# Mixed recurrent, attention and pooling layer with gated feed-forward network

A Trainium2 kernel in Tile, and a series of changes to it. Each change is traced through the code, then its result is given.

The kernel splits fp32 weights and activations into a rounded high part and a low part, and forms products from three matmuls, with the square-like products arranged as seven block products. TensorE accumulates in the PSUM pools, ScalarE and VectorE split, scale and evacuate, and DMAs keep intermediate q, k, v, gate and recurrence results in DRAM tiles. Side work such as the recurrence of each LRU chunk and the normalisation of k and q's sums of squares is queued in `bg` and run from the front by `tick` between matmuls. Tiles share slots by tag: "b", "c", "t" and "w" in `ap0`, "m" in `mp`, weights in `wp`. From `pin.append(PIN)` until `pin.clear()`, ScalarE and VectorE work run from `bg` through `act` and `dve` is kept in program order.

## The inputs

The reference program's inputs, by name, type and shape:

~~~text
x: float32 [1, 512, 1024]
norm_mix: float32 [1, 1024]
w_in: float32 [1, 1024, 8192]
b_gate: float32 [1, 3072]
w_pool: float32 [1, 4, 256, 256]
pool_scale: float32 [1, 1024]
conv_w: float32 [1, 4, 1024]
conv_b: float32 [1, 1024]
w_rg: float32 [1, 16, 64, 64]
b_rg: float32 [1, 1024]
w_ig: float32 [1, 16, 64, 64]
b_ig: float32 [1, 1024]
lru_lambda: float32 [1, 1024]
q_norm: float32 [1, 128]
k_norm: float32 [1, 128]
w_branch: float32 [1, 3, 1024, 1024]
w_out: float32 [1, 1024, 1024]
norm_ffn: float32 [1, 1024]
w_ffn_gate: float32 [1, 1024, 2816]
w_ffn_up: float32 [1, 1024, 2816]
w_ffn_down: float32 [1, 2816, 1024]
~~~

## The kernel

This version passes the check below. Parts that the changes do not touch are left out, as marked.

~~~python
from contextlib import ExitStack
import concourse.bass as bass
import concourse.tile as tile
from concourse import mybir
from concourse.masks import make_identity
from concourse._compat import with_exitstack
F32 = mybir.dt.float32
F32R = mybir.dt.float32r
BF16 = mybir.dt.bfloat16
AF = mybir.ActivationFunctionType
ALU = mybir.AluOpType
AX = mybir.AxisListType
PSUM = bass.MemoryType.PSUM
P = 128
S = 512
D = 1024
KT = D // P
NS = S // P
DFF = 2816
NF = DFF // P
EPS = 1e-6
HD = 128
QSCALE = float(HD) ** -0.5
EARLY = 300
PIN = 1
MANY = 20
WARM = 11
GBUFS = 28
KD = 8
H = S // 2
AHEAD = 200
PAD = 25
OFF = 16
STEPS = (0, 4, 8, 12)
NAW, NAT, NAB, NAC = 8, 8, 9, 7
NSP = 42
NLD = 12
BT0 = 33
PERIOD = 5
VEC_SIZES = [
# ... lines 41 to 43 left out
VOFF = {}
# ... lines 45 to 48 left out
NV = _o
ZSEG = {3: (0, 0, 512), 0: (1, 0, 128), 2: (1, 128, 384), 1: (2, 0, 256)}
ZORDER = ((3,), (0, 2), (1,))
ZW = (512, 512, 256)
WTSEG = {0: (0, 0, 0), 1: (1, 0, 1), 3: (2, 0, 2), 2: (2, 256, 2)}
WTW = (512, 384, 512)
@with_exitstack
def layer_kernel(ctx: ExitStack, tc: tile.TileContext, x, xt, vecs, w_in, w_qkv7, w_gate7, w_pool, w_rg, w_ig,
# ... lines 57 to 59 left out
    def kept(f):
        def run(*a, **k):
            i = f(*a, **k)
            return tc.keep_in_program_order(i) if pins else i
        return run
    class Kept:
        def __getattr__(self, n):
            return kept(getattr(nc.vector, n))
    act = kept(nc.scalar.activation)
    dve = Kept()
    cst = ctx.enter_context(tc.tile_pool(name="cst", bufs=1))
    mp = ctx.enter_context(tc.tile_pool(name="mp", bufs=4))
    wp = ctx.enter_context(tc.tile_pool(name="wp", bufs=3))
    late = ctx.enter_context(ExitStack())
    hstack = ctx.enter_context(ExitStack())
    hp = hstack.enter_context(tc.tile_pool(name="hp", bufs=1, side="right"))
    dr = ctx.enter_context(tc.tile_pool(name="dr", bufs=1, space=bass.MemoryType.DRAM))
    pools = {}
    def b4(shape, name, tag="b", dt=F32):
        bufs = {"w": NAW, "t": NAT, "b": NAB, "c": NAC}[tag]
        return pools["ap0"].tile([P] + shape, dt, tag=tag, name=name, bufs=bufs)
    specs = []
    def cols(ap, k0, nk, c0, nc_):
        return ap[k0 * P:(k0 + nk) * P, c0:c0 + nc_].rearrange("(k p) c -> p k c", p=P)
    def halves(t):
        return [t[:, 0:2, :], t[:, 2:4, :]]
    def weight_tiles(nh, nl, o=0):
        return [wp.tile([P, 1024 + 128], F32R, tag=tag, name=n)[:, o:o + 1024]
                for tag, n in (("whi", nh), ("wlo", nl))]
    def split_w(raw, shape, n, o=0):
        hi, lo = weight_tiles("whi" + n, "wlo" + n, o)
        if len(shape) == 3:
            hi, lo = (t.rearrange("p (a b) -> p a b", a=shape[1]) for t in (hi, lo))
        else:
            hi, lo = (t.rearrange("p (a b c) -> p a b c", a=shape[1], b=shape[2]) for t in (hi, lo))
        with tc.high_priority(60):
            act(hi, raw, AF.Copy)
            dve.tensor_tensor(lo, raw, hi.bitcast(F32), ALU.subtract)
        return hi, lo
    def add_direct(key, src, a, b):
        def make(n):
            raw = wp.tile([P, a, b], F32, tag="raw", name="raw" + n)
            nc.sync.dma_start(raw, src)
            return split_w(raw, [P, a, b], n)
        specs.append((key, make))
    def add_chunk256(key, ap, c0):
        add_direct(key + (0,), cols(ap, 0, 4, c0, 256), 4, 256)
        add_direct(key + (1,), cols(ap, 4, 4, c0, 256), 4, 256)
    def add_gate(br, c):
        add_chunk256(("gate", br, c), w_in, 5120 + br * 1024 + c * 256)
    def add_branch(br, c):
        add_chunk256(("br", br, c), w_branch[br], c * 256)
    def add_pool(g):
        add_chunk256(("pool", g), w_in, g * 256)
    def add_lru(c):
        add_chunk256(("lru", c), w_in, 1024 + c * 256)
    ORDER = ("11", "12", "S2", "S1", "S3", "S4", "22")
    WITH = {"11": "11", "12": "21", "S2": "T2", "S1": "T1", "S3": "T3", "S4": "22", "22": "T4"}
    CH = {"11": 0, "12": 0, "21": 1, "22": 1}
    KH = {"11": 0, "12": 1, "21": 0, "22": 1}
    VKQ = (2, 0, 1)
    BRANCHES = (1, 0, 2)
    POOL = (1, 0, 3, 2)
    GATES7 = ((1, 1), (2, 0), (2, 1))
    UNITS = [(t, 2, (2, 512)) for t in VKQ] + [(3 + n, 1, (2, 4, P)) for n in range(len(GATES7))]
    qraw = {}
    def seven_src(u, nm, i):
        if u < 3:
            return w_qkv7[u, CH[nm], KH[nm], i]
        br, cc = GATES7[u - 3]
        return w_gate7[2 * (br - 1) + cc, CH[nm], KH[nm]]
    def seven_load(n, nms):
        if n >= len(UNITS):
            return
        u, pieces, shape = UNITS[n]
        for nm in nms:
            for i in range(pieces):
                qraw[u, nm, i] = r = b4(list(shape), f"qw{u}{nm}{i}", "w")
                nc.sync.dma_start(r, seven_src(u, nm, i))
                if nm == "21":
                    nc.gpsimd.dma_start(r, seven_src(u, "22", i), accum_op=ALU.add)
    def sum_s2(u, i):
        qraw[u, "S2", i] = r = b4(list(UNITS[u if u >= 3 else VKQ.index(u)][2]), f"qs{u}{i}")
        src = qraw[u, "11", i]
        tc.keep_in_program_order(dve.tensor_tensor(r, qraw[u, "21", i], src, ALU.add))
        nc.gpsimd.dma_start(src, seven_src(u, "21", i), accum_op=ALU.add)
    def add_seven(un, nm, i):
        u, pieces, shape = UNITS[un]
        last = i == pieces - 1
        def make(n):
            if nm == "S4":
                r = qraw[u, "12", i]
                dve.tensor_tensor(r, r, qraw[u, "S2", i], ALU.add)
            src = qraw[u, {"S1": "21", "S3": "11", "S4": "12"}.get(nm, nm), i]
            o = 0
            if u >= 3:
                o = goffs.pop(0) if goffs else OFF
            parts = split_w(src, [P] + list(shape), n, o)
            if nm == "11" and un >= 3:
                sum_s2(u, i)
            if last:
                if un < 3:
                    seven_load(un + 1, {"S1": ("21",), "S3": ("11",), "S4": ("12",), "22": ("22",)}.get(nm, ()))
                elif un < len(UNITS) - 1:
                    seven_load(un + 1, {"11": ("21", "11"), "12": ("12",), "S2": ("22",)}.get(nm, ()))
            return parts
        specs.append((("seven", u, nm, i), make))
    goffs = list(STEPS)
    def add_then(f):
        specs[-1] = (specs[-1][0], lambda n, make=specs[-1][1]: (make(n), f())[0])
    for n in range(4):
        add_direct(("first", n), cols(w_in, 2 * n, 2, 5120, 512), 2, 512)
    for c in range(2, 4):
        add_gate(0, c)
    add_lru(0)
    add_lru(1)
    add_gate(1, 0)
    add_lru(2)
    add_gate(1, 1)
    add_then(lambda: seven_load(0, ("21", "11", "12", "22")))
    for n, (u, pieces, _) in enumerate(UNITS):
        for nm in ORDER:
            for i in range(pieces):
                add_seven(n, nm, i)
        if n == 0:
            add_lru(3)
    for c in POOL:
        add_pool(c)
    for br in BRANCHES[:2]:
        for c in range(4):
            add_branch(br, c)
    BORDER = ((0, "11"), (0, "S1"), (1, "S1"), (0, "S2"), (0, "12"), (0, "S3"), (1, "11"),
              (0, "S4"), (1, "S2"), (0, "22"), (1, "12"), (1, "S4"), (1, "S3"), (1, "22"))
    BY, BX = {}, {}
    BNEXT = {"11": ("21", BY), "S1": ("11", BX), "S2": ("12", BX)}
    boffs = list(STEPS)
    def bsrc(u, nm):
        return w_br7[u, CH[nm], KH[nm]]
    def add_branch7(u, nm):
        def make(n):
            if nm in ("12", "22"):
                t = wp.tile([P, 2, 4, P], F32, tag="raw", name="raw" + n)
# ... lines 202 to 228 left out
    def weights(*key):
        while key not in ready:
            emit_next()
        while len(ready) < 3 and state["i"] < state["stop"]:
            emit_next()
        return ready.pop(key)
    def mm3(ps, lh, ll, rh, rl, start, stop, skip=False):
        nc.tensor.matmul(ps, lh, rh, start=start, stop=False, skip_group_check=skip)
        nc.tensor.matmul(ps, lh, rl, start=False, stop=False, skip_group_check=skip)
        nc.tensor.matmul(ps, ll, rh, start=False, stop=stop, skip_group_check=skip)
# ... lines 239 to 246 left out
    vt = cst.tile([P, NV], F32, tag="vt", name="vt")
    def vcol(name, i=0):
        o = VOFF[name] + i
        return vt[:, o:o + 1]
    cst.tile([P, PAD], F32, tag="pad", name="pad")
    warm = cst.tile([P, S], BF16, tag="warm", name="warm")
    dve.memset(warm, 1.0)
    idn = cst.tile([P, P], F32, tag="idn", name="idn")
    make_identity(nc, idn)
    ones = cst.tile([P, P], F32, tag="ones", name="ones")
    nc.gpsimd.memset(ones, 1.0)
    mhalf = cst.tile([P, 32], F32, tag="mhalf", name="mhalf")
    nc.gpsimd.memset(mhalf, -0.5)
    def rsqrt(y, ms, n, sfx, t=None, eng=dve):
        if t is None:
            t = cst.tile([P] + list(n), F32, tag="rsq" + sfx[0], name="rsq" + sfx, bufs=2)
        e = mhalf[:, 0:n[0]] if len(n) == 1 else mhalf[:, 0:8].rearrange("p (a b) -> p a b", a=2)
        nc.gpsimd.tensor_tensor(t, ms, e, ALU.pow)
        eng.tensor_tensor(y, t, t, ALU.mult)
        eng.tensor_tensor(y, y, ms, ALU.mult)
        eng.tensor_scalar(y, y, -0.5, 1.5, ALU.mult, ALU.add)
        eng.tensor_tensor(y, y, t, ALU.mult)
    merged = []
    pairs = []
    bg = []
    abg = []
    pin = []
    def nothing():
        pass
    def tick(n=1):
        for _ in range(n):
            if abg:
                abg.pop(0)()
            for _ in range(1 + (len(bg) > MANY and "many" in state)):
                if bg:
                    was = list(pins)
                    pins.extend(pin)
                    bg.pop(0)()
                    pins[:] = was
    def half_chunk(pss, key, half, rhs, nticks, lo_last=False):
        wh, wl = weights(*key, half)
        if lo_last:
            for lo in range(2):
                for j in range(2):
                    for k in range(4 * half, 4 * half + 4):
                        for w, r in (((wl, 0),) if lo else ((wh, 0), (wh, 1))):
                            nc.tensor.matmul(pss[j], w[:, k % 4, j * P:(j + 1) * P], rhs[k][r],
                                             start=k == 0 and not lo and r == 0,
                                             stop=k == KT - 1 and bool(lo))
            return
        for j in range(2):
# ... lines 298 to 303 left out
    def chunk_psum(key, pool, pair=False):
        nm = "ps_" + "_".join(map(str, key))
        if pool is None:
            return [pmm.tile([P, S], F32, tag="mm", name=nm + f"_{j}") for j in range(2)]
        t = pool.tile([P, 2, S], F32, tag="mm", name=nm)
        return t if pair else [t[:, j, :] for j in range(2)]
    def chan_chunk(key, rhs, nticks=0, pool=None, pair=False):
        pss = chunk_psum(key, pool, pair)
        for half in range(2):
            half_chunk(pss if type(pss) is list else [pss[:, j, :] for j in range(2)], key, half, rhs,
                       nticks)
        return pss
    def merge(br, c, pss, gts):
        for j in range(2):
            if br == BRANCHES[0]:
                if j == 0:
                    pair = mp.tile([P, 2, S], F32, tag="m", name=f"m{c}")
# ... lines 321 to 328 left out
    qd = {(t, i): dr.tile([S, 512], F32, tag=f"qd{t}{i}", name=f"qd{t}{i}")
          for t in range(3) for i in range(2)}
    gd = {(br, c): dr.tile([2 * P, S], F32, tag=f"gd{br}{c}", name=f"gd{br}{c}")
          for br in range(2) for c in range(4)}
    gd7 = {(g, j): dr.tile([P, 2, S], F32, tag=f"gd7{g[0]}{g[1]}{j}", name=f"gd7{g[0]}{g[1]}{j}")
           for g in GATES7 for j in range(2)}
    yd = [[dr.tile([P, 4, S], F32R, tag=f"yd{p_}{i}", name=f"yd{p_}{i}") for i in range(2)]
          for p_ in "hl"]
    HH = [hp.tile([P, 4, S], F32R, tag=f"HH{i}", name=f"HH{i}") for i in range(2)]
    HL = [hp.tile([P, 4, S], F32R, tag=f"HL{i}", name=f"HL{i}") for i in range(2)]
    hn = [(HH[k // 4][:, k % 4, :], HL[k // 4][:, k % 4, :]) for k in range(KT)]
    qrs = cst.tile([P, 2, 4, 8], F32, tag="qrs", name="qrs")
    qss = cst.tile([P, 4, 8], F32, tag="qss", name="qss")
    invpos = cst.tile([P, 16], F32, tag="invpos", name="invpos")
    qg = cst.tile([P, 1], F32, tag="qg", name="qg")
    cpos = cst.tile([P, 8], F32, tag="cpos", name="cpos")
    cneg = cst.tile([P, 8], F32, tag="cneg", name="cneg")
    with ExitStack() as first:
        ap0 = first.enter_context(tc.tile_pool(name="ap0", bufs=1))
        pools["ap0"] = ap0
        pb = first.enter_context(tc.tile_pool(name="pb", bufs=4, space=PSUM))
        def w4(shape, name, dt=F32):
            return b4(shape, name, "w", dt)
        def t4(shape, name, dt=F32):
            return b4(shape, name, "t", dt)
        wps = pb.tile([P, 2, S], F32, tag="mm", name="warm_ps")
# ... lines 355 to 359 left out
        def load_xt(k):
            nc.sync.dma_start(xts[k], xt[k * P:(k + 1) * P, :])
# ... lines 362 to 369 left out
        raw0 = wp.tile([P, 2, 512], F32, tag="raw", name="raw0")
# ... lines 371 to 393 left out
        rx = cst.tile([P, NS], F32, tag="rx", name="rx")
        rbt = b4([2, S], "rb")
        rb = rbt[:, 0, :]
        def input_rms():
            ssq = cst.tile([P, NS, 2], F32, tag="ssqa", name="ssqa")
            ms = cst.tile([P, NS], F32, tag="msa", name="msa")
# ... lines 400 to 407 left out
        def rms_broadcast():
            ps = pb.tile([P, 2, S], F32, tag="mm", name="rbps")[:, 0, :]
# ... lines 410 to 416 left out
        BT = {}
        BQ = {(i, j): (HH[i][:, :, j * H:(j + 1) * H], HL[i][:, :, j * H:(j + 1) * H])
# ... lines 419 to 430 left out
        def hblk(i, j):
            return [hf[2 * i + n][:, :, j * H:(j + 1) * H] for n in range(2)]
        def diff_h(nm, a, sign, b):
            BT[nm] = mp.tile([P, 4, H], F32, tag="m", name=f"h{nm}")
# ... lines 435 to 439 left out
        def split_t(nm):
            h, l = t4([4, H], f"h{nm}h", F32R), t4([4, H], f"h{nm}l", F32R)
            act(h, BT[nm], AF.Copy)
            dve.tensor_tensor(l, BT[nm], h.bitcast(F32), ALU.subtract)
            BQ[nm] = h, l
        def prepare_t():
            return [lambda: diff_h("T1", lambda: hblk(0, 0), 1, lambda: hblk(0, 1)),
                    lambda: diff_h("T2", lambda: halves(BT["T1"]), -1, lambda: hblk(1, 1)),
                    lambda: diff_h("T3", lambda: hblk(1, 1), 1, lambda: hblk(0, 1)),
                    lambda: diff_h("T4", lambda: halves(BT["T2"]), -1, lambda: hblk(1, 0)),
                    lambda: split_t("T2"), lambda: split_t("T1"), lambda: split_t("T3"), lambda: split_t("T4")]
        def lru_constants():
            dve.tensor_scalar(qg, vcol("q_norm"), QSCALE, None, ALU.mult)
            lam = vt[:, VOFF["lru_lambda"]:VOFF["lru_lambda"] + 8]
            lt = [cst.tile([P, 8], F32, tag=f"lt{i}", name=f"lt{i}") for i in range(5)]
# ... lines 455 to 482 left out
        LH = (slice(0, 64), slice(64, 128))
        bigx = cst.tile([P, 8], F32, tag="bigx", name="bigx")
        def load_lru_weights():
            raw = wp.tile([P, 8, P], F32, tag="raw", name="rawl")
# ... lines 487 to 498 left out
        def state_tile(c, name):
            return mp.tile([P, 2, S], F32, tag="m", name=name) if c else b4([2, S], name)
        def lru_chunk(c):
            pair = chan_chunk(("lru", c), hn, 1, pb, True)
            u, xc = pair, b4([2, S], f"xc{c}", "c")
            with tc.high_priority(EARLY):
                for j in range(2):
                    dve.tensor_scalar(xc[:, j, :], pair[:, j, :], vcol("conv_w", 24 + 2 * c + j),
                                      vcol("conv_b", 2 * c + j), ALU.mult, ALU.add)
            st = lru[c] = {"xc": xc}
            def conv(ds=(1, 2, 3)):
                for d in ds:
                    for j in range(2):
                        dve.scalar_tensor_tensor(xc[:, j, d:], u[:, j, 0:S - d],
                                                 vcol("conv_w", 8 * (3 - d) + 2 * c + j),
                                                 xc[:, j, d:], ALU.mult, ALU.add)
            def split():
                st["h"], st["l"] = b4([2, S], f"xch{c}", "c", F32R), b4([2, S], f"xcl{c}", "c", F32R)
                dve.tensor_copy(st["h"], xc)
                dve.tensor_tensor(st["l"], xc, st["h"].bitcast(F32), ALU.subtract)
                st["r"], st["i"] = state_tile(c, f"lr{c}"), state_tile(c, f"li{c}")
            def gates(j):
                ct = 2 * c + j
                ps = pb.tile([P, 2, S], F32, tag="mm", name=f"lg{c}{j}")
                for n, (w, x_) in enumerate((("h", "h"), ("h", "l"), ("l", "h"))):
                    for two in range(2):
                        q = LH[two]
                        nc.tensor.matmul(ps[:, two, :], lw[w][q, ct, :], st[x_][q, j, :],
                                         start=n == 0, stop=n == 2)
                for two in range(2):
                    q, o = LH[two], LH[1 - two]
                    act(st["r"][q, j, :], ps[q, two, :], AF.Sigmoid, bias=vcol("b_rg", ct)[q, :])
                    act(st["i"][q, j, :], ps[o, two, :], AF.Sigmoid, bias=bigx[o, ct:ct + 1])
            def tanh():
                st["t"] = xc
                dve.tensor_tensor(st["i"], st["i"], xc, ALU.mult)
                for j in range(2):
                    ct = 2 * c + j
                    act(st["t"][:, j, :], st["r"][:, j, :], AF.Tanh, scale=cpos[:, ct:ct + 1])
            def early(f):
                with tc.high_priority(EARLY):
                    f()
            def both():
                gates(0)
                gates(1)
            if c >= 2:
                return [lambda d=d: conv((d,)) for d in range(1, 4)], split, both, tanh
            return lambda: early(conv), lambda: early(split), both, tanh
        def lru_exp(cs):
            for c in cs:
                for j in range(2):
                    r = lru[c]["r"][:, j, :]
                    ct = 2 * c + j
                    e = act(r, r, AF.Exp, scale=cneg[:, ct:ct + 1])
                    if c >= 2:
                        tc.keep_in_program_order(e)
            for c in cs:
                lru[c]["s"] = b4([2, S], f"ls{c}", "c")
                e = act(lru[c]["s"], lru[c]["t"], AF.Sqrt)
                if c >= 2:
                    tc.keep_in_program_order(e)
        def lru_decay(c):
            e, t = lru[c]["r"], lru[c]["t"]
            dve.scalar_tensor_tensor(t, e, 1.0, t, ALU.add, ALU.mult)
            if c < 2:
                dve.tensor_scalar(t, t, -1.0, 1.0, ALU.mult, ALU.add)
            else:
                act(t, t, AF.Identity, scale=-1.0, bias=1.0)
        def lru_input(c):
            e, s_ = lru[c]["r"], lru[c]["s"]
            dve.scalar_tensor_tensor(s_, e, 1.0, s_, ALU.add, ALU.mult)
            dve.tensor_tensor(s_, s_, lru[c]["i"], ALU.mult)
        def lru_scan(c):
            t, s_ = lru[c]["t"], lru[c]["s"]
            h = lru[c]["i"]
            for j in range(2):
                dve.tensor_tensor_scan(h[:, j, :], t[:, j, :], s_[:, j, :], 0.0, ALU.mult, ALU.add)
            lru[c] = h, t
        def lru_high(c):
            y, t = lru[c]
            act(t.bitcast(F32R), y, AF.Copy)
        def lru_store(c):
            y, t = lru.pop(c)
            h, l = t.bitcast(F32R), y.bitcast(F32R)
            dve.tensor_tensor(l, y, h.bitcast(F32), ALU.subtract)
            for d, t in zip(yd, (h, l)):
                nc.gpsimd.dma_start(d[c // 2][:, 2 * (c % 2):2 * (c % 2) + 2, :], t)
        lru = {}
        pss = [chunk_psum(("gate", 0, c), pb) for c in range(2)]
        for k in range(KT):
            if k % 2 == 0:
                wh, wl = weights("first", k // 2)
            for w, x_ in ((wh, 0), (wl, 0), (wh, 1)):
                for n in range(4):
                    nc.tensor.matmul(pss[n // 2][n % 2], w[:, k % 2, n * P:(n + 1) * P], hu[k][x_],
                                     start=k == 0 and w is wh and x_ == 0,
                                     stop=k == KT - 1 and x_ == 1)
            if k == 3:
                input_rms()
        bg.append(rms_broadcast)
        bg.extend([lambda n=n: norm_h(n) for n in range(4)])
        bg[2:2] = [lambda: gate_store(0, 0, pss[0], False)]
        bg[4:4] = [lambda: gate_store(0, 1, pss[1], False)]
        pss.append(chan_chunk(("gate", 0, 2), hu, 2, pb))
        bg.append(lambda: gate_store(0, 2, pss[2], False))
        bg.extend([lru_constants, load_lru_weights])
        pss.append(chan_chunk(("gate", 0, 3), hu, 2, pb))
        gate_store(0, 3, pss[3], False)
        tick(len(bg))
        def gate1(c):
            gate_store(1, c, chan_chunk(("gate", 1, c), hn, 1, pb), True)
        def step(*fs):
            bg.append(lambda: [f() for f in fs])
        def of(f, c):
            return lambda: f(c)
        pt = prepare_t()
        c0, s0, g0, t0 = lru_chunk(0)
        step(c0), step(s0), step(pt[0]), step(pt[1])
        c1, s1, g1, t1 = lru_chunk(1)
        step(g0, pt[2]), step(pt[3]), step(c1), step(s1, t0)
        gate1(0)
        step(pt[4]), step(pt[5], g1), step(t1), step()
        c2, s2, g2, t2 = lru_chunk(2)
        step(of(lru_exp, (0, 1)), c2[0]), step(c2[1]), step(c2[2]), step(s2)
        gate1(1)
        step(pt[6]), step(pt[7]), step(of(lru_decay, 0)), step(of(lru_input, 0)), step(g2), step(of(lru_scan, 0))
        step(t2)
        for f, c in ((lru_decay, 1), (lru_input, 1), (lru_scan, 1), (lru_high, 0), (lru_high, 1), (lru_store, 0), (lru_store, 1)):
            step(of(f, c))
        def rows(t, i, j):
            return qd[t, i][j * H:(j + 1) * H, :].rearrange("(a p) c -> p a c", p=P)
        def store(t, i, j, r):
            nc.gpsimd.dma_start(rows(t, i, j), r)
        def soon(n, f):
            bg.extend([nothing] * (n - len(bg)))
            bg.insert(n, f)
        def post(t, i, j, r):
            if t == 2:
                store(t, i, j, r)
                return
            sq = b4([2, 512], f"sq{t}{i}{j}")
            act(sq, r, AF.Square)
            soon(3, lambda: post1(t, i, j, r, sq))
        def post1(t, i, j, r, sq):
            if t == 0:
                dve.tensor_reduce(qss[:, 2 * j:2 * j + 2, 4 * i:4 * i + 4],
                                  sq.rearrange("p a (b d) -> p a b d", d=HD), AX.X, ALU.add)
                summed.append((i, j))
                store(t, i, j, r)
                return
            s_ = cst.tile([P, 8], F32, tag="ssq", name=f"ssq{t}{i}{j}", bufs=2)
            dve.tensor_reduce(s_, sq.rearrange("p a (b d) -> p (a b) d", d=HD), AX.X, ALU.add)
            dve.tensor_scalar(s_, s_, 1.0 / HD, EPS, ALU.mult, ALU.add)
            soon(3, lambda: post2(t, i, j, r, s_))
        def post2(t, i, j, r, s_):
            y = cst.tile([P, 8], F32, tag="krs", name=f"krs{i}{j}", bufs=2)
            rsqrt(y.rearrange("p (a b) -> p a b", a=2), s_.rearrange("p (a b) -> p a b", a=2), (2, 4),
                  f"q{t}{i}{j}")
            soon(7, lambda: post3(t, i, j, r, y))
        def post3(t, i, j, r, y):
            v = r.rearrange("p a (b d) -> p (a b) d", d=HD)
            for n in range(8):
                act(v[:, n, :], v[:, n, :], AF.Copy, scale=y[:, n:n + 1])
            store(t, i, j, r)
        summed = []
        def q_scales():
            assert len(summed) == 4
            f = qss.rearrange("p s h -> p (s h)")
            y = [qrs[:, n].rearrange("p s h -> p (s h)") for n in range(2)]
# ... lines 668 to 670 left out
        def tok_product(t, nm, ps, first):
            bh, bl = BQ[WITH[nm]]
            for i in range(2):
# ... lines 674 to 678 left out
                for a in range(2):
                    ts_ = slice(a * P, (a + 1) * P)
                    for kk in range(2):
                        k = 2 * i + kk
                        for n, (b_, a_) in enumerate(((bh, ah), (bh, al), (bl, ah))):
                            nc.tensor.matmul(ps[:, a, :], b_[:, k, ts_], a_[:, kk, :],
                                             start=first and n == k == 0, stop=n == 2 and k == 3,
                                             skip_group_check=True)
                    tick()
        pin.append(PIN)
        for t in VKQ:
# ... lines 690 to 697 left out
            def final(key, src):
                if t == 2:
                    p = b4([2, 512], f"p{key[0]}{key[1]}")
                    with tc.high_priority(EARLY):
                        act(p, src, AF.Copy, scale=-1.0 if key[0] else 1.0)
                    bg.append(lambda: nc.gpsimd.dma_start(rows(t, *key), p, accum_op=ALU.add))
                    return
                with tc.high_priority(EARLY):
                    dve.tensor_tensor(r[key], r[key], src, ALU.subtract if key[0] else ALU.add)
                bg.append(lambda t=t, key=key, v=r[key]: post(t, *key, v))
            def bank(nm):
                ps[nm] = pb.tile([P, 2, 512], F32, tag="mm", name=f"ps_q{t}{nm}")
                return ps[nm]
            for nm in ORDER:
                if nm in ("11", "12", "S1", "22"):
                    bank(nm)
                dst = {"S2": "11", "S3": "11", "S4": "S1"}.get(nm, nm)
                tok_product(t, nm, ps[dst], dst == nm)
                if nm == "11":
                    snap((0, 0), ps["11"])
                elif nm == "12":
                    final((0, 0), ps["12"])
                elif nm == "S2":
                    snap((0, 1), ps["11"])
                elif nm == "S1":
                    snap((1, 1), ps["S1"])
                elif nm == "S3":
                    final((1, 1), ps["11"])
                    snap((1, 0), ps["11"])
                elif nm == "S4":
                    final((0, 1), ps["S1"])
                else:
                    final((1, 0), ps["22"])
                if (t, nm) == (VKQ[1], "S4"):
                    step(g3), step(t3)
                if (t, nm) == (VKQ[2], "11"):
                    step(of(lru_exp, (3,)))
                    for _ in range(6):
                        step()
                    for f, c in ((lru_decay, 3), (lru_input, 3), (lru_scan, 3), (lru_high, 3), (lru_store, 3)):
                        step(of(f, c)), step()
            if t == VKQ[0]:
                step(of(lru_exp, (2,)))
                c3, s3, g3, t3 = lru_chunk(3)
                step(of(lru_decay, 2)), step(c3[0]), step(of(lru_input, 2)), step(c3[1]), step(of(lru_scan, 2))
                step(c3[2], of(lru_high, 2)), step(s3), step(of(lru_store, 2))
        def gate_done(g, j, t, ps):
            br, cc = g
            with tc.high_priority(EARLY):
                dve.tensor_tensor(t, t, ps, ALU.add)
            for w in range(2):
                act(t[:, w, :], t[:, w, :], AF.Sigmoid, scale=-1.0 if j else 1.0,
                    bias=vcol("b_gate", 8 * br + 2 * (2 * cc + w) + j))
            nc.gpsimd.dma_start(gd7[g, j], t)
        SKIP = (0, 1, 0)
        for n, g in enumerate(GATES7):
            tx, ty = b4([2, S], f"gx{n}"), b4([2, S], f"gy{n}")
            for _ in range(SKIP[n]):
                dve.memset(pb.tile([P, 2, S], F32, tag="mm", name="skip_g")[:, 0, 0:1], 0.0)
            Y = pb.tile([P, 2, S], F32, tag="mm", name=f"ps_gy{n}")
            X = pb.tile([P, 2, S], F32, tag="mm", name=f"ps_gx{n}")
            lo, hi = slice(0, H), slice(H, S)
            plan = {"11": (Y, 1, True, tx, lo, Y, hi),
# ... lines 761 to 763 left out
                    "S3": (Y, 1, False, ty, lo, Y, hi),
                    "S4": (X, 1, False, None, None, None, None),
                    "22": (Y, 0, False, None, None, None, None)}
            for nm in ORDER:
                ps, half, first_, t, ts_, src, ss = plan[nm]
                product(weights("seven", 3 + n, nm, 0), BQ[WITH[nm]], ps, half, first_, True)
                if t is not None:
                    with tc.high_priority(EARLY):
                        act(t[:, :, ts_], src[:, :, ss], AF.Copy)
                if nm == "S4":
                    gate_done(g, 0, tx, X)
                if nm == "22":
                    gate_done(g, 1, ty, Y)
                tick(2)
                if (n, nm) == (1, "12"):
                    q_scales()
        while bg:
            tick()
        pin.clear()
        pins.clear()
    pmms = late.enter_context(ExitStack())
    sp = late.enter_context(tc.tile_pool(name="sp", bufs=1, reuse_waits="tile"))
    pmm = pmms.enter_context(tc.tile_pool(name="pmm", bufs=3, space=PSUM, reuse_waits="tile"))
    def slot(name, dt=F32, shape=(S,)):
        return sp.tile([P] + list(shape), dt, tag="s", name=name, bufs=NSP - NLD)
    def slot_ld(name, shape=(S,), dt=F32):
        return sp.tile([P] + list(shape), dt, tag="l", name=name, bufs=NLD)
    def slot_r(name, shape=(S,)):
        return slot(name, F32R, shape)
    def split_hl(src, nm):
        h = slot_r(nm + "h")
        l = slot_r(nm + "l")
        act(h, src, AF.Copy)
        dve.tensor_tensor(l, src, h.bitcast(F32), ALU.subtract)
        return h, l
    with ExitStack() as mix:
        ap1 = mix.enter_context(tc.tile_pool(name="ap1", bufs=1, reuse_waits="tile"))
        pz = mix.enter_context(tc.tile_pool(name="pz", bufs=2, space=PSUM, reuse_waits="tile"))
        paux = mix.enter_context(tc.tile_pool(name="paux", bufs=3, space=PSUM, reuse_waits="tile"))
        wth = [ap1.tile([P, w], F32R, tag=f"wth{i}", name=f"wth{i}") for i, w in enumerate(WTW)]
        wtl = [ap1.tile([P, w], F32R, tag=f"wtl{i}", name=f"wtl{i}") for i, w in enumerate(WTW)]
        nc.gpsimd.memset(wth[2][:, 0:P].bitcast(F32), 0.0)
        nc.gpsimd.memset(wtl[2][:, 0:P].bitcast(F32), 0.0)
        Ks = [ap1.tile([P, S + 1], F32, tag=f"K{a}", name=f"K{a}") for a in range(2)]
        for K in Ks:
            nc.gpsimd.memset(K, 0.0)
        ahead = ap1.tile([P, S], BF16, tag="ahead", name="ahead")
# ... lines 811 to 817 left out
        def load_pool_weights(h):
            raw = wp.tile([P, 4, 256], F32, tag="raw", name=f"rawp{h}")
# ... lines 820 to 826 left out
        def evac_u(ps, name):
            u = slot(name)
            act(u, ps, AF.Copy)
            return u
# ... lines 831 to 843 left out
        def pool_back(g, j):
            wh, wl = pool_w[g]
            hl = pool_p[g]
            ps = paux.tile([P, S], F32, tag="aux", name=f"pps{g}{j}")
# ... lines 848 to 856 left out
        def queue_pool_back(g):
            for j in range(2):
                bg.append(lambda j=j: pool_back(g, j))
            if g == POOL[1]:
                bg.append(lambda: load_pool_weights(1))
# ... lines 862 to 875 left out
        def branch(br, c, rhs):
            gts = gate_load(br, c)
            if br == 0:
                tick()
            merge(br, c, chan_chunk(("br", br, c), rhs, 1), gts)
        ysb = {}
        def head_tasks(h):
# ... lines 883 to 885 left out
            def load():
                for t in range(3):
                    r = slot_ld(f"at{h}{t}", (NS, HD))
                    nc.sync.dma_start(r, qd[t, g][:, hd].rearrange("(b p) c -> p b c", p=P))
                    st["raw", t] = r
            def trans():
                for t, gcol in ((0, qg), (1, vcol("k_norm"))):
                    pt = paux.tile([P, S], F32, tag="aux", name=f"pq{h}{t}")
# ... lines 894 to 906 left out
            def scores(a):
                z = pz.tile([P, S], F32, tag="z", name=f"z{h}_{a}")
# ... lines 909 to 916 left out
                K = Ks[a % 2]
                A = ap1.tile([P, S], F32, tag="A", name=f"A{h}_{a}", bufs=6)
                E = ap1.tile([P, S], F32, tag="E", name=f"E{h}_{a}", bufs=2)
# ... lines 920 to 930 left out
            def wtrans():
                for n, (c0, blocks) in enumerate(((0, [(i, 0) for i in range(4)]),
                                                  (0, [(i, 1) for i in range(1, 4)]),
                                                  (P, [(3, 3), (2, 2), (3, 2)]))):
                    pt = paux.tile([P, S], F32, tag="aux", name=f"pw{h}_{n}")
# ... lines 936 to 943 left out
            def yout():
                ps = paux.tile([P, S], F32, tag="aux", name=f"py{h}")
# ... lines 946 to 955 left out
        BH = {nm: [None] * 4 for nm in ("11", "S1", "12", "S2", "S3", "S4", "22")}
        V = {}
        def split_y(nm, n, hi, lo, src):
            act(hi, src, AF.Copy)
            dve.tensor_tensor(lo, src, hi.bitcast(F32), ALU.subtract)
            BH[nm][n] = hi, lo
# ... lines 962 to 979 left out
        def third_part(n):
            y, b = ysb[n + 4], ysb[n][:, H:S]
            hl = [slot_ld(f"B34{p_}{n}", (2, H), F32R) for p_ in "hl"]
            dve.tensor_tensor(b, y[:, H:S], b, ALU.subtract)
            split_y("S3", n, *(t[:, 0, :] for t in hl), b)
            split_y("S4", n, *(t[:, 1, :] for t in hl), y[:, H:S])
        def fourth_part(n):
            y, v = ysb[n + 4], V["f", n // 2][:, n % 2, :]
            t = slot_r(f"B22{n}", (2, H))
            dve.scalar_tensor_tensor(v, v, -1.0, y[:, 0:H], ALU.mult, ALU.subtract)
            split_y("22", n, t[:, 0, :], t[:, 1, :], v)
# ... lines 991 to 1007 left out
        for i in range(2):
            yhl = [hp.tile([P, 4, S], F32R, tag=f"{t}{i}", name=f"y{t}{i}") for t in ("HH", "HL")]
# ... lines 1010 to 1016 left out
        cor = ctx.enter_context(tc.tile_pool(name="cor", bufs=8, side="right", reuse_waits="tile"))
        def corner(shape, name, dt=F32):
            return cor.tile([P] + shape, dt, tag="r", name=name)
# ... lines 1020 to 1030 left out
    fp = ctx.enter_context(tc.tile_pool(name="fp", bufs=4, space=PSUM, reuse_waits="tile"))
    for n in range(2):
        nc.vector.memset(fp.tile([P, 2, S], F32, tag="mm", name=f"skip{n}")[:, 0, 0:1], 0.0)
    mt = [None] * KT
    with ExitStack() as third:
        ap2 = third.enter_context(tc.tile_pool(name="ap2", bufs=4, reuse_waits="tile"))
        bg.extend([lambda n=n: third_part(n) for n in range(4)] + [lambda n=n: fourth_part(n) for n in range(4)])
        gts = {}
        for u in range(2):
            for i in range(2):
                gts[u, i] = ap2.tile([P, 2, S], F32, tag="g", name=f"g2{u}{i}")
# ... lines 1042 to 1066 left out
        def gate7(u, i):
            t, m = snaps[u, i], pairs[2 * u + i]
            dve.tensor_tensor(t, t, gts[u, i], ALU.mult)
            nc.gpsimd.dma_start(m, t, accum_op=ALU.add)
        for u, nm in BORDER:
            z, half, first_, sn, ts_ = plan[nm]
            if (u, z) not in bank:
                bank[u, z] = fp.tile([P, 2, S], F32, tag="mm", name=f"ps_b{z}{u}")
# ... lines 1075 to 1083 left out
            if sn is not None:
                if (u, sn) not in snaps:
                    snaps[u, sn] = ap2.tile([P, 2, S], F32, tag="t", name=f"bt{u}{sn}")
# ... lines 1087 to 1097 left out
    with ExitStack() as ffn:
        gp = ffn.enter_context(tc.tile_pool(name="gp", bufs=GBUFS))
        def g4(shape, name, dt=F32):
            return gp.tile([P] + shape, dt, tag="g", name=name)
        def small(name, bufs=1, tag=None, dt=F32):
            return gp.tile([P, S], dt, tag=tag or name, name=name, bufs=bufs)
        onesr = cst.tile([P, P + OFF], F32R, tag="onesr", name="onesr")[:, OFF:]
        act(onesr, ones, AF.Copy)
        rb2 = gp.tile([P, S], F32, tag="rb2", name="rb2", bufs=1)
        lo, hi = slice(0, H), slice(H, S)
        ORDER7 = ("11", "S1", "12", "S2", "S3", "22", "S4")
        LONE = ("11", "S1", "S2", "12", "S3", "S4", "22")
        DOWN = NF // 2
        LAST = DOWN - 1
        steps = [(c + e, nm) for c in range(0, LAST, 2) for nm in ORDER7 for e in range(2)] + [(LAST, nm) for nm in LONE]
        WA, WB, WC, WR = {}, {}, {}, {}
        A = {}
        made = [0, 0, 0]
        offs = []
        RMS_AT = 12
        def fsrc(c, nm):
            return w_ff7[c, CH[nm], KH[nm]]
        def load_a(c):
            new = g4 if c < 2 else corner
            WA[c], WB[c] = new([2, 4, P], f"wa{c}"), new([2, 4, P], f"wb{c}")
            nc.sync.dma_start(WB[c], fsrc(c, "21"))
            nc.gpsimd.dma_start(WB[c], fsrc(c, "22"), accum_op=ALU.add)
            nc.sync.dma_start(WA[c], fsrc(c, "11"))
        def load_to(upto):
            while made[1] < min(upto, DOWN):
                load_a(made[1])
                made[1] += 1
        def fetch_a(upto):
            while made[2] < min(upto, len(steps)):
                c, nm = steps[made[2]]
                made[2] += 1
                if nm in ("12", "22"):
                    WR[c, nm] = t = wp.tile([P, 2, 4, P], F32, tag="raw", name=f"wr{c}_{nm}")
# ... lines 1136 to 1173 left out
        BF = {}
# ... lines 1175 to 1184 left out
        def first_t():
            hold["t", "S1"] = t = g4([4, H], "t1")
            for c in range(2):
                dve.tensor_tensor(t[:, 2 * c:2 * c + 2, :], ys[c][:, :, lo], ys[c][:, :, hi], ALU.subtract)
            split_b("S1")
# ... lines 1190 to 1195 left out
        def third_t():
            hold["t", "S3"] = t = g4([4, H], "t3")
            for c in range(2):
                dve.tensor_tensor(t[:, 2 * c:2 * c + 2, :], ys[2 + c][:, :, hi], ys[c][:, :, hi], ALU.subtract)
            split_b("S3")
        for c in range(4):
# ... lines 1202 to 1221 left out
            with tc.high_priority(EARLY):
                for j in range(2):
                    if c % 2 == 0:
                        x1p[c // 2, j] = mp.tile([P, 2, S], F32, tag="m", name=f"x1{c}{j}")
# ... lines 1226 to 1254 left out
        def rms2():
            q = hold.pop("q")
            ps = fp.tile([P, 2, S], F32, tag="mm", name="ps_rms2")
# ... lines 1258 to 1273 left out
        def scaled(t):
            r = bass.broadcast_tensor_aps(t, rb2.rearrange("p (a s) -> p a s", a=1))[1]
            dve.tensor_tensor(t, t, r, ALU.mult)
            act(t[:, 0, :], t[:, 0, :], AF.Silu)
        def gated_act(tx, ty):
            for i, t in enumerate((tx, ty)):
                dve.tensor_tensor(tx[:, i, :], t[:, 0, :], t[:, 1, :], ALU.mult)
# ... lines 1281 to 1302 left out
        for n, (c, nm) in enumerate(steps):
# ... lines 1304 to 1309 left out
            if (c, z) not in banks:
                banks[c, z] = fp.tile([P, 2, S], F32, tag="mm", name=f"ps_{z}{c}")
# ... lines 1312 to 1333 left out
        for m in range(4):
            t = fp.tile([P, 2, S], F32, tag="mm", name=f"ps_d{m}")
            pds += [t[:, 0, :], t[:, 1, :]]
        DORDER = ("11", "12", "S1", "S2", "S3", "S4", "22")
        dsets = [(nm, q, kh) for nm in DORDER for q in range(2) for kh in range(2)]
        DX, DY, DR, DA, DB = {}, {}, {}, {}, {}
        def dsrc(nm, q, kh):
            return w_fd7[q, CH[nm], KH[nm], kh]
        def dload(nm, q, kh, buf):
            buf[q, kh] = t = corner([2, 4, P], f"dw{nm}{q}{kh}")
            nc.sync.dma_start(t, dsrc(nm, q, kh))
        def dadd(nm, q, kh, buf):
            nc.gpsimd.dma_start(buf[q, kh], dsrc(nm, q, kh), accum_op=ALU.add)
        NEXT = {"11": ("21", DY), "S1": ("11", DX), "S2": ("12", DX)}
        dmade = [0, 0]
        def dfetch(upto):
            while dmade[1] < min(upto, len(dsets)):
                nm, q, kh = dsets[dmade[1]]
                dmade[1] += 1
                if nm in ("12", "22"):
                    DR[nm, q, kh] = t = wp.tile([P, 2, 4, P], F32, tag="raw", name=f"dr{nm}{q}{kh}")
# ... lines 1355 to 1371 left out
        def ablk(i, kh, j):
            return [acts[4 * i + 2 * kh + n][:, :, j * H:(j + 1) * H] for n in range(2)]
        def pinned(i):
            if DB.get("late"):
                tc.keep_in_program_order(i)
# ... lines 1377 to 1383 left out
        def in_place(dst, sign, op, other, khs=(0, 1)):
            for kh in khs:
                for t, o in zip(ablk(dst[0], kh, dst[1]), ablk(other[0], kh, other[1])):
                    pinned(dve.scalar_tensor_tensor(t, t, sign, o, ALU.mult, op))
        def both(nm, i, j):
            return [lambda kh=kh: split_d2(nm, kh, i, j) for kh in range(2)]
# ... lines 1390 to 1395 left out
        LATER = {"11": [lambda kh=kh: in_place((0, 1), -1.0, ALU.add, (1, 1), (kh,)) for kh in range(2)]
# ... lines 1397 to 1421 left out
        def store(q, i, ts_, ws=slice(0, 2)):
            rows = out[q * 512:(q + 1) * 512, ts_].rearrange("(w i p) t -> i p w t", w=2, i=2)
            nc.sync.dma_start(rows[i][:, ws], x1p[q, i][:, ws, ts_])
        lo, hi, full = slice(0, H), slice(H, S), slice(0, S)
        XY = {(q, z): fp.tile([P, 2, S], F32, tag="mm", name=f"ps_d{z}{q}")
# ... lines 1427 to 1434 left out
        def add(q, i, ts_, z, ss):
            t, ps = x1p[q, i][:, :, ts_], XY[q, z][:, :, ss]
            dve.tensor_tensor(t, t, ps, ALU.subtract if i else ALU.add)
# ... lines 1438 to 1466 left out
_INS = ["x", "xt", "vecs", "w_in", "w_qkv7", "w_gate7", "w_pool", "w_rg", "w_ig", "w_branch", "w_br7", "w_out",
        "w_ff7", "w_ffn_down", "w_down7"]
def kernel(**inputs):
# ... lines 1470 to 1492 left out
    for name in _INS:
        a = _np.ascontiguousarray(lay[name])
        arrays[f"in_{name}_dram"] = a
        args.append(nc.dram_tensor(f"in_{name}_dram", a.shape, _mybir.dt.from_np(a.dtype),
                                   kind="ExternalInput").ap())
    o = nc.dram_tensor("out_0_dram", (D, S), F32, kind="ExternalOutput").ap()
# ... lines 1499 to 1503 left out
~~~

## The check

Each version is built for the chip and then run in the instruction-level simulator with its race detector on. The run must end, and the outputs must be finite and agree with the reference within bounds. A version can fail by a data race (a PSUM bank conflict among them), a semaphore race, a deadlock, NaN or inf, wrong values, a read of memory that it has not written, or a refusal by the build. The simulator fills memory that was never written with NaN and refuses most reads of bytes that still belong to an earlier tile. Tile gives a tile its slot at its first write; tiles of one tag take their slots in the order in which the code first writes them, while other ready work may be reordered; a deadlock over slots is found when the kernel is built.

## Change 1, to the kernel above

~~~diff
--- before.py
+++ after.py
@@ -580,6 +580,7 @@
         def lru_store(c):
             y, t = lru.pop(c)
             h, l = t.bitcast(F32R), y.bitcast(F32R)
+            act(h, y, AF.Copy)
             dve.tensor_tensor(l, y, h.bitcast(F32), ALU.subtract)
             for d, t in zip(yd, (h, l)):
                 nc.gpsimd.dma_start(d[c // 2][:, 2 * (c % 2):2 * (c % 2) + 2, :], t)
@@ -619,11 +620,16 @@
         gate1(0)
         step(pt[4]), step(pt[5], g1), step(t1), step()
         c2, s2, g2, t2 = lru_chunk(2)
-        step(of(lru_exp, (0, 1)), c2[0]), step(c2[1]), step(c2[2]), step(s2)
+        for f in c2:
+            step(f)
+        step(s2)
         gate1(1)
-        step(pt[6]), step(pt[7]), step(of(lru_decay, 0)), step(of(lru_input, 0)), step(g2), step(of(lru_scan, 0))
-        step(t2)
-        for f, c in ((lru_decay, 1), (lru_input, 1), (lru_scan, 1), (lru_high, 0), (lru_high, 1), (lru_store, 0), (lru_store, 1)):
+        step(pt[6]), step(pt[7]), step(g2), step(t2), step()
+        step(of(lru_exp, (0, 1)))
+        for _ in range(4):
+            step()
+        for f, c in ((lru_decay, 0), (lru_input, 0), (lru_scan, 0), (lru_decay, 1), (lru_input, 1), (lru_scan, 1),
+                     (lru_store, 0), (lru_store, 1)):
             step(of(f, c))
         def rows(t, i, j):
             return qd[t, i][j * H:(j + 1) * H, :].rearrange("(a p) c -> p a c", p=P)
~~~

The change adds the high-part copy to `lru_store`, drops the `lru_high` steps of chunks 0 and 1, and queues their `lru_exp` and later steps after `t2`. Two things are to be checked: whether the seven "c" slots admit `ls0` and `ls1` after chunk 2's tiles, and whether `lr0` and `li0` free their "b" slots in time for the value product's tiles.

`b4` gives tag "c" `NAC` = 7 slots. At `lru_chunk(2)` at most `xc`, `xch`, `xcl` of chunks 0 and 1 plus `xc2` are live: seven. `bg` is popped from the front, so `g0` and `g1`, last readers of those `xch` and `xcl`, precede `s2`, and `xch2`, `xcl2` reuse freed slots. `g2` precedes `lru_exp` and frees these; `ls0`, `ls1` join only `xc0`, `xc1`, `xc2`: five of seven.

Tag "b" has nine. Of the eighteen entries after `gate1(1)`, `lru_input(0)`, last reader of `lr0`, is twelfth and `lru_store(0)`, last user of `li0`, seventeenth. Through "S1", `lr0`, `li0`, two `qs` tiles, `p00` and one tile per `snap` (three) make eight. At six ticks a product, both LRU tiles are gone by tick 30, when "S3" adds two tiles: eight. Four older entries in front would still leave neither: eight. "S4" consumes the `qs` tiles, so the last two `p` tiles fit.

Chunks 2 and 3 copy `y` twice, unchanged until the subtraction.

Verdict: it passes the check.

Result: the version passed the check.

## Change 2, to the kernel above

This one passes the check and is taken as given; a later change starts from it.

~~~diff
--- before.py
+++ after.py
@@ -730,17 +730,17 @@
                     final((1, 0), ps["22"])
                 if (t, nm) == (VKQ[1], "S4"):
                     step(g3), step(t3)
-                if (t, nm) == (VKQ[2], "11"):
-                    step(of(lru_exp, (3,)))
-                    for _ in range(6):
+                    for _ in range(4):
                         step()
-                    for f, c in ((lru_decay, 3), (lru_input, 3), (lru_scan, 3), (lru_high, 3), (lru_store, 3)):
-                        step(of(f, c)), step()
+                    step(of(lru_exp, (2, 3)))
+                    for _ in range(4):
+                        step()
+                    for f, c in ((lru_decay, 2), (lru_input, 2), (lru_scan, 2), (lru_decay, 3), (lru_input, 3),
+                                 (lru_scan, 3), (lru_store, 2), (lru_store, 3)):
+                        step(of(f, c))
             if t == VKQ[0]:
-                step(of(lru_exp, (2,)))
                 c3, s3, g3, t3 = lru_chunk(3)
-                step(of(lru_decay, 2)), step(c3[0]), step(of(lru_input, 2)), step(c3[1]), step(of(lru_scan, 2))
-                step(c3[2], of(lru_high, 2)), step(s3), step(of(lru_store, 2))
+                bg.extend(c3), step(s3)
         def gate_done(g, j, t, ps):
             br, cc = g
             with tc.high_priority(EARLY):
@@ -749,7 +749,7 @@
                 act(t[:, w, :], t[:, w, :], AF.Sigmoid, scale=-1.0 if j else 1.0,
                     bias=vcol("b_gate", 8 * br + 2 * (2 * cc + w) + j))
             nc.gpsimd.dma_start(gd7[g, j], t)
-        SKIP = (0, 1, 0)
+        SKIP = (0, 1, 1)
         for n, g in enumerate(GATES7):
             tx, ty = b4([2, S], f"gx{n}"), b4([2, S], f"gy{n}")
             for _ in range(SKIP[n]):
~~~

## Change 3, on top of change 2

~~~diff
--- before.py
+++ after.py
@@ -23,7 +23,6 @@
 QSCALE = float(HD) ** -0.5
 EARLY = 300
 PIN = 1
-MANY = 20
 WARM = 11
 GBUFS = 28
 KD = 8
@@ -117,7 +116,7 @@
     WITH = {"11": "11", "12": "21", "S2": "T2", "S1": "T1", "S3": "T3", "S4": "22", "22": "T4"}
     CH = {"11": 0, "12": 0, "21": 1, "22": 1}
     KH = {"11": 0, "12": 1, "21": 0, "22": 1}
-    VKQ = (2, 0, 1)
+    VKQ = (2, 1, 0)
     BRANCHES = (1, 0, 2)
     POOL = (1, 0, 3, 2)
     GATES7 = ((1, 1), (2, 0), (2, 1))
@@ -277,7 +276,7 @@
         for _ in range(n):
             if abg:
                 abg.pop(0)()
-            for _ in range(1 + (len(bg) > MANY and "many" in state)):
+            for _ in range(1 + (len(bg) > 8 and "many" in state)):
                 if bg:
                     was = list(pins)
                     pins.extend(pin)
@@ -574,12 +573,10 @@
             for j in range(2):
                 dve.tensor_tensor_scan(h[:, j, :], t[:, j, :], s_[:, j, :], 0.0, ALU.mult, ALU.add)
             lru[c] = h, t
-        def lru_high(c):
-            y, t = lru[c]
-            act(t.bitcast(F32R), y, AF.Copy)
         def lru_store(c):
             y, t = lru.pop(c)
             h, l = t.bitcast(F32R), y.bitcast(F32R)
+            act(h, y, AF.Copy)
             dve.tensor_tensor(l, y, h.bitcast(F32), ALU.subtract)
             for d, t in zip(yd, (h, l)):
                 nc.gpsimd.dma_start(d[c // 2][:, 2 * (c % 2):2 * (c % 2) + 2, :], t)
@@ -619,11 +616,16 @@
         gate1(0)
         step(pt[4]), step(pt[5], g1), step(t1), step()
         c2, s2, g2, t2 = lru_chunk(2)
-        step(of(lru_exp, (0, 1)), c2[0]), step(c2[1]), step(c2[2]), step(s2)
+        for f in c2:
+            step(f)
+        step(s2)
         gate1(1)
-        step(pt[6]), step(pt[7]), step(of(lru_decay, 0)), step(of(lru_input, 0)), step(g2), step(of(lru_scan, 0))
-        step(t2)
-        for f, c in ((lru_decay, 1), (lru_input, 1), (lru_scan, 1), (lru_high, 0), (lru_high, 1), (lru_store, 0), (lru_store, 1)):
+        step(pt[6]), step(pt[7]), step(g2), step(t2), step()
+        step(of(lru_exp, (0, 1)))
+        for _ in range(4):
+            step()
+        for f, c in ((lru_decay, 0), (lru_input, 0), (lru_scan, 0), (lru_decay, 1), (lru_input, 1), (lru_scan, 1),
+                     (lru_store, 0), (lru_store, 1)):
             step(of(f, c))
         def rows(t, i, j):
             return qd[t, i][j * H:(j + 1) * H, :].rearrange("(a p) c -> p a c", p=P)
@@ -638,7 +640,7 @@
                 return
             sq = b4([2, 512], f"sq{t}{i}{j}")
             act(sq, r, AF.Square)
-            soon(3, lambda: post1(t, i, j, r, sq))
+            soon(2, lambda: post1(t, i, j, r, sq))
         def post1(t, i, j, r, sq):
             if t == 0:
                 dve.tensor_reduce(qss[:, 2 * j:2 * j + 2, 4 * i:4 * i + 4],
@@ -649,12 +651,12 @@
             s_ = cst.tile([P, 8], F32, tag="ssq", name=f"ssq{t}{i}{j}", bufs=2)
             dve.tensor_reduce(s_, sq.rearrange("p a (b d) -> p (a b) d", d=HD), AX.X, ALU.add)
             dve.tensor_scalar(s_, s_, 1.0 / HD, EPS, ALU.mult, ALU.add)
-            soon(3, lambda: post2(t, i, j, r, s_))
+            soon(2, lambda: post2(t, i, j, r, s_))
         def post2(t, i, j, r, s_):
             y = cst.tile([P, 8], F32, tag="krs", name=f"krs{i}{j}", bufs=2)
             rsqrt(y.rearrange("p (a b) -> p a b", a=2), s_.rearrange("p (a b) -> p a b", a=2), (2, 4),
                   f"q{t}{i}{j}")
-            soon(7, lambda: post3(t, i, j, r, y))
+            soon(3, lambda: post3(t, i, j, r, y))
         def post3(t, i, j, r, y):
             v = r.rearrange("p a (b d) -> p (a b) d", d=HD)
             for n in range(8):
~~~

The change swaps the q and k products, folds `lru_high` into `lru_store`, queues `lru_exp` for chunks 0 and 1 after `t2`, lowers the `bg` threshold and shortens the `soon` delays. Two things are to be checked: whether `summed` holds four entries when `q_scales` asserts it, and whether "b" slots held by `lr0` and `li0` are freed before later tiles need them.

`post1` appends to `summed` only for `t == 0`, and `VKQ = (2, 1, 0)` puts that product last. At k's "S4" nineteen LRU entries are queued (2 + 4 + 1 + 4 + 8). The eighteen entries after `gate1(1)`, at most eight from v and chunk 3's four are fewer than the 78 ticks of v and k before that. With k's four posts of four entries and q's four `post` and four `post1`, at most 43 remain to pop. Ticks from there are 6 in k's "22", 42 in q, and two after each of nine gate products: 66, each popping at least one entry. `soon` pads only when fewer than two or three entries wait, so it adds nothing to a longer backlog. Few entries are left for the last 18 ticks, and `summed` reaches four.

Tag "b" has `NAB` = 9 slots. Of eighteen entries after `gate1(1)`, `lru_input(0)` is twelfth and `lru_store(0)` seventeenth; v's entries are appended behind them. Through "S1", `lr0`, `li0`, two `qs`, `p00` and three snapshots make eight. "S3" adds two after tick 30, when `lr0` and `li0` are gone: eight. The `qs` tiles end before product "S4", so the last two `p` tiles fit.

Verdict: it passes the check.

Result: the version passed the check.

## Change 4, on top of change 3

~~~diff
--- before.py
+++ after.py
@@ -620,7 +620,7 @@
             step(f)
         step(s2)
         gate1(1)
-        step(pt[6]), step(pt[7]), step(g2), step(t2), step()
+        step(g2, pt[6]), step(t2, pt[7]), step(), step(), step()
         step(of(lru_exp, (0, 1)))
         for _ in range(4):
             step()
~~~

The change queues `g2` and `t2` in the same steps as `pt[6]` and `pt[7]`, each ahead of its split, and keeps the step count with empty steps. Two things are to be checked: whether `lr2` and `li2` can get "m" slots while `hT3` and `hT4` await their splits, and whether `BQ` holds "T3" and "T4" before `tok_product` looks them up.

`mp` has `bufs=4`. The four `diff_h` calls fill tag "m" with `hT1` to `hT4`; `pt[4]` and `pt[5]` split T2 and T1, and `g1` puts `lr1` and `li1` in those two slots. So when the step `(g2, pt[6])` is popped, `hT3`, `hT4`, `lr1` and `li1` hold all four. `state_tile` draws `lr2` from the same tag, and the first Sigmoid of `g2` needs a fifth slot.

These steps are queued after `gate1(1)` and popped by `tok_product`, after `pin.append(PIN)`. `tick` extends `pins`, so `kept` holds each activation in program order. `hT3` is released by `split_t("T3")`, whose `act(h, BT[nm], AF.Copy)` stands behind that Sigmoid; the split of `hT4` is one step later. `lr1` and `li1` wait for `lru_exp` and the steps after it, later still. All four holders wait for an activation behind the one that waits for a slot: zero slots can come free.

`BQ` is no obstacle: "S3" looks up "T3" after twenty-four ticks and "22" looks up "T4" after thirty-six. The circle closes when the kernel is built.

Verdict: it deadlocks.

Result: the version deadlocked.

~~~text
DeadlockException: Deadlock detected!
Tile raw84_2753 (needed by I-2754, InstDMACopy from kernel.py::101) is waiting for a slot of tag 'raw' of pool 'wp' (bufs=3); all of that tag's slots are held by raw32_1318, raw33_1337, raw83_2719.
Tile lr2_1009 (needed by I-1033, InstActivation from kernel.py::61) is waiting for a slot of tag 'm' of pool 'mp' (bufs=4); all of that tag's slots are held by hT3_760, hT4_775, li1_819, lr1_818.
Tile whi31_1295 (needed by I-1297, InstActivation from kernel.py::61) is waiting for a slot of tag 'whi' of pool 'wp' (bufs=3); all of that tag's slots are held by whi26_1195, whi27_1212, whi30_1277.
[cut]
~~~
